# Two-layer trunk with hybrid attention and a routed mixture of experts

A Trainium2 kernel in Tile, and a series of changes to it. Each change is traced through the code, then its result is given.

Each of the two layers ends in an expert stage that adds its results to four `acc` banks `ya`; the experts are packed into eleven groups of 128 slots. For a group, `slots_of` gathers tokens with one-hot matmuls, `front` runs the gate and up products into one `mm` bank, and `back` transposes the activations into `hT`, runs the down products and, except for the last group, scatters them with `combine`. Weight blocks are fetched on the sync queue into 47 numbered places, each a one-slot tag handed out by `Arena` in code order. Tokens beyond an expert's 64 or 32 slots are handled by `rest`, inside a `tc.If` that is scheduled as one unit. Small rotating tags (`t2` with 4 slots, `mm` with 4, `sil` and `sT` with 2, `hT` and `gs` with 1) and the dependencies tracked on them order the engines.

## The inputs

The reference program's inputs, by name, type and shape:

~~~text
x: float32 [1, 256, 1024]
p: float32 [2, 1, 256, 256]
positions: int32 [1, 256]
w_in: float32 [2, 1024, 5704]
diff_lambda: float32 [2, 4, 64]
diff_subln_g: float32 [2, 128]
w_branch_diff: float32 [2, 512, 1024]
w_branch_dsa: float32 [2, 512, 1024]
w_out: float32 [2, 1024, 1024]
ln1_g: float32 [2, 1024]
ln1_b: float32 [2, 1024]
w_route_group: float32 [2, 1024, 4]
b_route_group: float32 [2, 4]
w_route_expert: float32 [2, 1024, 32]
b_route_expert: float32 [2, 32]
w_exp_gate: float32 [2, 4, 8, 1024, 256]
w_exp_up: float32 [2, 4, 8, 1024, 256]
w_exp_down: float32 [2, 4, 8, 256, 1024]
w_ple: float32 [2, 256, 1024]
w_ple_gate: float32 [2, 1024, 1024]
ln2_g: float32 [2, 1024]
ln2_b: float32 [2, 1024]
~~~

## The kernel

This version passes the check below. Parts that the changes do not touch are left out, as marked.

~~~python
import math
from contextlib import ExitStack
import numpy as np
import concourse.bass as bass
import concourse.tile as tile
from concourse import mybir
from concourse.bass import ds
from concourse._compat import with_exitstack
F32 = mybir.dt.float32
F32R = mybir.dt.float32r
BF16 = mybir.dt.bfloat16
F16 = mybir.dt.float16
I32 = mybir.dt.int32
AF = mybir.ActivationFunctionType
OP = mybir.AluOpType
AX = mybir.AxisListType
PSUM = bass.MemoryType.PSUM
D = 1024
S = 256
DEPTH = 2
P = 128
KT = D // P
TT = S // P
HD = 64
ROT = 16
HALF = 8
THETA = 500000.0
TOPK = 64
NG, EPG = 4, 8
NE = NG * EPG
FE = 256
PLE = 256
EPS = 1e-5
NEG = -1e30
GONE = -3e38
TAKEN = -3.2e38
ALPHA = (2 * DEPTH) ** 0.25
FAR = 1000.0
NFIX = 6
NBIG = 12
SEC = ["iq", "sq", "sk", "sv", "dq", "dk", "dv", "ga0", "ga1", "gb0", "gb1"]
N_IN = 4 * len(SEC)
O_BR = N_IN
O_OUT = O_BR + 8
O_PLE = O_OUT + 8
O_PLG = O_PLE + 2
O_EXP = O_PLG + 8
N_SLOT = O_EXP + 6 * NE
class Arena:
    def __init__(self, n):
        self.n, self.clock, self.low = n, 0, n
        self.free_at = {b: b - n for b in range(n)}
    def take(self, load, young):
        assert self.free_at, "the arena is full"
        order = sorted(self.free_at, key=self.free_at.get)
        b = order[0] if load else order[max(0, len(order) - 1 - young)]
        del self.free_at[b]
        self.low = min(self.low, len(self.free_at))
        return b
    def give(self, b):
        self.clock += 1
        assert b not in self.free_at
        self.free_at[b] = self.clock
@with_exitstack
def tile_hybrid_trunk(ctx: ExitStack, tc: tile.TileContext, x_in, xT_in, pT_in, pos_in, ws, wik, wrt, lnv,
                      brt, lamv, sublnv, out, places=47, t2b=4, young=4, gsb=1, hTb=1, silb=2, nring=5, early=(4, 5, 6), nahead=4, apart=8, npre=36, wA=1, wB=1, wC=1, wD=1, wE=3, inorder=2, e0=3, e1=3,  nearly_=0, peng_=1, ifat=3, im=0, df=0, dh=15, nol=0, diag=1, rpool='0000', lastemb=1, lastat=6, pre_if=(4,5), npair=6, fh=False, fg=0, order=(0,1,2,6,3,7,4,8,5,9,10), engs=None, nemb=1, nwarm=9, nfine=2, nah=4, o1=False, o2=False, o3=True, o4=True, order2=True, pa=2, pb=7, f1=True):
    nc = tc.nc
    V, A, G = nc.vector, nc.scalar, nc.gpsimd
    class Tensor:
        last = None
        def matmul(self, *a, **k):
            self.last = nc.tensor.matmul(*a, **k)
        def transpose(self, *a, **k):
            self.last = nc.tensor.transpose(*a, **k)
    PE = Tensor()
    def behind(*instructions):
        c = ExitStack()
        for i in instructions:
            if i is not None:
                c.enter_context(tc.issue_after(i.ins))
        return c
    def in_turn():
        return tc.issue_after(PE.last.ins)
    cp = ctx.enter_context(tc.tile_pool(name="cp", bufs=1))
    wk = ctx.enter_context(tc.tile_pool(name="wk", bufs=2))
    ps = ctx.enter_context(tc.tile_pool(name="ps", bufs=4, space=PSUM))
    cnt = [0]
    def nm(s):
        cnt[0] += 1
        return f"{s}_{cnt[0]}"
    def acc():
        return ps.tile([P, 512], F32, tag="acc", bufs=4, name=nm("acc"))
    def bank():
        return ps.tile([P, 512], F32, tag="mm", bufs=4, name=nm("mm"))
    def wt(shape, dt, tag, bufs):
        return wk.tile(shape, dt, tag=tag, bufs=bufs, name=nm(tag))
    arena = Arena(places)
    class Held:
        def __init__(self, shape, dt=F32, load=False, place=None):
            self.b = arena.take(load, young) if place is None else place
            self.t = wk.tile([P, 1024], dt, tag=f"a{self.b}", bufs=1, name=nm("a"))
            if len(shape) == 2:
                names = "a b"
                self.v = self.t[:, :shape[0] * shape[1]].rearrange("p (a b) -> p a b", a=shape[0])
            else:
                self.v = self.t[:, :shape[0]]
        def free(self):
            arena.give(self.b)
    class Gathered:
        def __init__(self, held=True):
            self.h = Held([KT, P]) if held else None
            self.half = [self.h.v[:, 4 * i:4 * i + 4, :] if held else t2([P, 4, P]) for i in range(2)]
        def free(self):
            if self.h:
                self.h.free()
    def free(*hs):
        for h in hs:
            h.free()
    def load(l, i, shape):
        r = Held(shape, load=True)
        nc.sync.dma_start(r.t, ws[l, i])
        return r
    class Split:
        def __init__(self, nb):
            self.hi = [Held([4, S], F32R) for _ in range(nb // 4)]
            self.lo = [Held([4, S], F32R) for _ in range(nb // 4)]
        def get(self, k, t):
            ts = slice(t * P, (t + 1) * P)
            return self.hi[k // 4].v[:, k % 4, ts], self.lo[k // 4].v[:, k % 4, ts]
        def put(self, q, t, src):
            ts = slice(t * P, (t + 1) * P)
            split(self.hi[q].v[:, :, ts], self.lo[q].v[:, :, ts], src)
        def free(self):
            free(*self.hi, *self.lo)
    def t2(shape, dt=F32):
        return wt(shape, dt, "t2", t2b)
    def cuts(shape):
        t, at = t2(shape), [0]
        def cut(*shape, rows=P):
            n = math.prod(shape)
            c = t[:rows, at[0]:at[0] + n]
            at[0] += n
            assert at[0] <= 512
            names = "abc"[:len(shape)]
            return c.rearrange(f"p ({' '.join(names)}) -> p {' '.join(names)}", **dict(zip(names, shape)))
        return cut
    def bcast_load(src, offset, n, t):
        nc.sync.dma_start(t, bass.AP(tensor=src.tensor, offset=src.offset + offset, ap=[[0, P], [1, n]]))
    copied = [None, None]
    def split(hi, lo, src, eng=V):
        copied[0] = A.activation(hi, src, AF.Copy)
        copied[1] = eng.tensor_tensor(lo, src, hi, op=OP.subtract)
    if nwarm:
        z = t2([P, 512], BF16)
        V.memset(z, 0.0)
        b = bank()
        for _ in range(nwarm):
            PE.matmul(b, z[:, :P], z, start=True, stop=True)
        A.activation(wt([P, TT, 1], F32, "rs", 1)[:, 0], z[:, :1], AF.Sin)
    xT = Split(KT)
    ahead, ready = [], []
    nearly, peng = nearly_, peng_
    x0 = [Held([4, S]) for _ in range(2)]
    for k in range(0, KT, 2):
        w = Held([2, 512], load=True)
        ahead.append(w)
        step = 1 if k < nfine else 2
        for i in range(0, 2, step):
            c = slice(k % 4 + i, k % 4 + i + step)
            xv = x0[k // 4].v[:, c, :]
            nc.sync.dma_start(xv, xT_in[:, k + i:k + i + step, :])
            nc.sync.dma_start(w.t[:, i * 512:(i + step) * 512], ws[0, k // 2, :, i * 512:(i + step) * 512])
            split(xT.hi[k // 4].v[:, c, :], xT.lo[k // 4].v[:, c, :], xv)
    free(*x0)
    x = None
    identr = cp.tile([P, P], F32R, name="identr")
    ident = identr.bitcast(F32)
    identb = cp.tile([P, P], BF16, name="identb")
    trib = cp.tile([P, P], BF16, name="trib")
    onesb = cp.tile([P, P], BF16, name="onesb")
    cmb = cp.tile([P, S], BF16, name="cmb")
    iom = cp.tile([P, P], F16, name="iom")
    kbon = cp.tile([P, NE], F32, name="kbon")
    few = cp.tile([P, 8], F32, name="few")
    kid, mhalf, nlams = few[:, 0:2], few[:, 2:6], few[:, 6:6 + DEPTH]
    cs = cp.tile([P, TT, HALF], F32, name="cs")
    sn = cp.tile([P, TT, HALF], F32, name="sn")
    def causal(t):
        return cmb[:, P * (TT - 1 - t):]
    def constants():
# ... lines 191 to 229 left out
        PIF = 3.14159250259
# ... lines 231 to 238 left out
    def factors(lv):
        cut = cuts([P, 512])
        lp, le = cut(DEPTH, 2, HD), cut(DEPTH, 2)
        lvv = lv.v.rearrange("p (l a b d) -> p l a b d", l=DEPTH, a=2, b=2)
        for l in range(DEPTH):
            V.tensor_tensor(lp[:, l], lvv[:, l, :, 0, :], lvv[:, l, :, 1, :], op=OP.mult)
        lv.free()
        V.tensor_reduce(le, lp, axis=AX.X, op=OP.add)
        A.activation(le, le, AF.Exp)
        V.tensor_tensor(nlams, le[:, :, 1], le[:, :, 0], op=OP.subtract)
        for l in range(DEPTH):
            V.tensor_scalar(nlams[:, l:l + 1], nlams[:, l:l + 1], -(0.8 - 0.6 * math.exp(-0.3 * l)), None, op0=OP.add)
    def mm3(o, xs, wh, wl, start, stop):
        PE.matmul(o, xs[0], wh, start=start, stop=False)
        PE.matmul(o, xs[0], wl, start=False, stop=False)
        PE.matmul(o, xs[1], wh, start=False, stop=stop)
    def parts(w, ring=None, eng=V, old=False):
        if ring:
            ring.append(ring.pop(0))
        r = Held([2, 512], F32R, load=old, place=ring[-1] if ring else None)
        split(r.v[:, 0, :], r.v[:, 1, :], w, eng)
        return r
    def proj(l, first, nk, xs, apart=0, ahead=(), ready=()):
        o = [acc() for _ in range(TT)]
        late = []
        def mm(t, kt, w):
            mm3(o[t], xs.get(kt, t), w.v[:, 0, :], w.v[:, 1, :], kt == 0, kt == nk - 1)
        for s in range(nk // 2):
# ... lines 267 to 285 left out
        return o
    def small_T(o, xs, kt, wh, wl):
        hi, lo = xs.hi[kt // 4].v[:, kt % 4, :], xs.lo[kt // 4].v[:, kt % 4, :]
        PE.matmul(o, wh, hi, start=kt == 0, stop=False)
        PE.matmul(o, wl, hi, start=False, stop=False)
        PE.matmul(o, wh, lo, start=False, stop=kt == KT - 1)
    def transpose4(src, xs, q, t):
        b = bank()
        for j in range(4):
            PE.transpose(b[:, j * P:(j + 1) * P], src[:, j * P:(j + 1) * P], ident)
        xs.put(q, t, b.rearrange("p (j q) -> p j q", j=4))
    def wide(i, l):
        r = Held([D])
        nc.sync.dma_start(r.v[0:1], lnv[l, i:i + 1])
        G.partition_broadcast(r.v, r.v[0:1])
        return r
    def halves(x):
        return [[x[t].v[:, h * 512:(h + 1) * 512] for h in range(2)] for t in range(TT)]
    class Norm:
        def __init__(self, z, y, g, b, done, resid=None):
            self.z, self.y, self.g, self.b, self.done, self.resid = z, y, g, b, done, resid
            self.st = wt([P, TT, 2, 6], F32, "st", 1)
            self.mv = wt([P, TT, 2], F32, "mv", 1)
            self.rs = wt([P, TT, 1], F32, "rs", 1)
        def stats(self, t):
            for h in range(2):
                if self.resid:
                    self.resid(t, h)
                V.bn_stats(self.st[:, t, h, :], self.z[t][h])
            V.bn_aggr(self.mv[:, t, :], self.st[:, t])
            V.tensor_scalar(self.rs[:, t], self.mv[:, t, 1:2], EPS, None, op0=OP.add)
            return G.tensor_tensor(self.rs[:, t], self.rs[:, t], mhalf[:, :1], op=OP.pow)
        def apply(self, t, ordered=False):
            i = None
            for h in range(2):
                c = slice(h * 512, (h + 1) * 512)
                y = self.y[t].v[:, c]
                with behind(i if ordered else None):
                    V.scalar_tensor_tensor(y, self.z[t][h], self.mv[:, t, 0:1], self.g[:, c], op0=OP.subtract, op1=OP.mult)
                i = V.scalar_tensor_tensor(y, y, self.rs[:, t], self.b[:, c], op0=OP.mult, op1=OP.add)
                self.done(t, h)
            return i
    def rope(q, nh, E):
        cb = cs[:, :, None, :].to_broadcast([P, TT, nh, HALF])
        sb = sn[:, :, None, :].to_broadcast([P, TT, nh, HALF])
        qa, qb = q[:, :, :, 0:HALF], q[:, :, :, HALF:ROT]
        r = t2([P, 4, TT, 8, HALF])
        E.tensor_tensor(r[:, 0, :, :nh], qa, cb, op=OP.mult)
        E.tensor_tensor(r[:, 1, :, :nh], qb, sb, op=OP.mult)
        E.tensor_tensor(r[:, 2, :, :nh], qb, cb, op=OP.mult)
        E.tensor_tensor(r[:, 3, :, :nh], qa, sb, op=OP.mult)
        E.tensor_tensor(qa, r[:, 0, :, :nh], r[:, 1, :, :nh], op=OP.subtract)
        E.tensor_tensor(qb, r[:, 2, :, :nh], r[:, 3, :, :nh], op=OP.add)
    def heads_T(o, scale, late=False):
        q, qT = Held([TT, 512]), Held([4, S])
        for t in range(TT):
            A.activation(q.v[:, t, :], o[t], AF.Copy)
        rope(q.v.rearrange("p t (h d) -> p t h d", d=HD), 8, V)
        def turned_():
            for t in range(TT):
                b = bank()
                for j in range(4):
                    PE.transpose(b[:, j * P:(j + 1) * P], q.v[:, t, j * P:(j + 1) * P], ident)
                A.activation(qT.v[:, :, t * P:(t + 1) * P], b.rearrange("p (j q) -> p j q", j=4), AF.Copy, scale=scale)
            q.free()
# ... lines 351 to 356 left out
    for l in range(DEPTH):
# ... lines 358 to 435 left out
        def softmax_rows(b, per, nk, sums):
            mx = wt([P, 4], F32, "mx", 4)
            V.tensor_reduce(mx[:, :per], b.rearrange("p (a k) -> p a k", k=nk), axis=AX.X, op=OP.max, negate=True)
            e = t2([P, 512])
            for i in range(per):
                A.activation(e[:, i * nk:(i + 1) * nk], b[:, i * nk:(i + 1) * nk], AF.Exp, bias=mx[:, i:i + 1],
                             accum_out=sums[i])
            return e
        def keys_first(e, n):
            b = bank()
            for j in range(n):
                PE.transpose(b[:, j * P:(j + 1) * P], e[:, j * P:(j + 1) * P], ident)
            eT = t2([P, 512])
            A.activation(eT[:, :n * P], b[:, :n * P], AF.Copy)
            return eT
        def projected_values(o):
            r = Held([TT, 512])
            for t in range(TT):
                A.activation(r.v[:, t, :], o[t], AF.Copy)
            return r
# ... lines 456 to 520 left out
        def gate(h, i):
            g = Held([TT, 512])
            o = proj(l, 28 + 8 * i + 4 * h, KT, xT)
            for t in range(TT):
                A.activation(g.v[:, t, :], o[t], AF.Sigmoid)
            return g
        qs = float(HD ** -0.5)
        index_key()
        def then(o, *qs):
            for q in qs:
                if hasattr(q, "later"):
                    with in_turn():
                        q.later()
            return o
# ... lines 535 to 605 left out
        def add_mix(t, h):
            xv = x[t].v[:, h * 512:(h + 1) * 512]
            V.scalar_tensor_tensor(xv, xv, ALPHA, o[h][t], op0=OP.mult, op1=OP.add)
        wple = {}
        class Embed:
            def __init__(self, q):
                self.q = q
                self.w = [load(l, O_PLG + 2 * q + k4, [4, 256]) for k4 in range(2)]
                if q % 2 == 0:
                    wple[q // 2] = load(l, O_PLE + q // 2, [4, 256])
            def run(self, t):
                self.products(t)
                self.gate()
                self.add(t)
            def products(self, t, some=range(KT + 2)):
                q, ts = self.q, slice(t * P, (t + 1) * P)
                if 0 in some:
                    self.b = bank()
                b = self.b
                for k in some:
                    if k < KT:
                        PE.matmul(b[:, :256], xtT[k // 4].v[:, k % 4, ts], self.w[k // 4].v[:, k % 4, :], start=k == 0,
                                  stop=False)
                    else:
                        PE.matmul(b[:, 256:], pT[:, k - KT, ts], wple[q // 2].v[:, 2 * (q % 2) + k - KT, :], start=False,
                                  stop=k == KT + 1)
            def gate(self):
                b = self.b
                g = wt([P, 256], F32, "sil", silb)
                A.activation(g, b[:, :256], AF.Sigmoid)
                V.tensor_tensor(g, g, b[:, 256:], op=OP.mult)
                e = t2([P, 2, 256], F32R)
                split(e[:, 0, :], e[:, 1, :], g)
                self.e = e
            def add(self, t):
                q, e = self.q, self.e
                yq = ya[t][q // 2][:, (q % 2) * 256:(q % 2 + 1) * 256]
                for i in range(2):
                    PE.matmul(yq, identr, e[:, i, :], start=False, stop=False)
                if t == TT - 1:
                    free(*self.w)
                    if q % 2:
                        wple[q // 2].free()
        xtT = [Held([4, S]) for _ in range(2)]
        logits = bank()
        ya = [[acc() for _ in range(2)] for _ in range(TT)]
        alphai = wt([P, 2 * P], F32, "hT", hTb)[:, :P]
        V.tensor_scalar(alphai, ident, ALPHA, None, op0=OP.mult)
        emb = {0: Embed(0)}
        def turn(t, h):
            b = bank()
            for j in range(4):
                PE.transpose(b[:, j * P:(j + 1) * P], x[t].v[:, h * 512 + j * P:h * 512 + (j + 1) * P], ident)
            A.activation(xtT[h].v[:, :, t * P:(t + 1) * P], b.rearrange("p (j q) -> p j q", j=4), AF.Copy)
        def route(t, some=range(KT)):
            for k in some:
                PE.matmul(logits[:, t * 36:(t + 1) * 36], xtT[k // 4].v[:, k % 4, t * P:(t + 1) * P], wr36.v[:, k, :],
                          start=k == 0, stop=k == KT - 1)
        def residual(t, h):
            PE.matmul(ya[t][h], alphai, x[t].v[:, h * 512:(h + 1) * 512], start=True, stop=False)
        def normed(t, h):
            if t == 0:
                turn(t, h)
            elif h == 0:
                for f in (lambda: residual(0, 0), lambda: route(0), lambda: emb[0].products(0, range(0, wA)),
                          lambda: turn(1, 0)):
                    with in_turn():
                        f()
            else:
                for f in (lambda: emb[0].products(0, range(wA, wB)), lambda: turn(1, 1), lambda: route(1, range(4)),
                          lambda: emb[0].products(0, range(wB, wC)), lambda: route(1, range(4, KT)),
                          lambda: residual(0, 1), lambda: residual(1, 0), lambda: residual(1, 1)):
                    with in_turn():
                        f()
                if wD > wC:
                    with in_turn():
                        emb[0].products(0, range(wC, wD))
        norm = Norm(halves(x), x, lng.v, lnb.v, normed, add_mix)
        for t in range(TT):
            norm.stats(t)
            norm.apply(t, o1 and t == 1)
        free(lng, lnb, wr36)
        lv = logits[:, :TT * 36].rearrange("p (t n) -> p t n", t=TT)
# ... lines 689 to 725 left out
        cw = wt([P, TT, NE], F32, "cw", 1)
        posm = wt([P, TT, NE], F32, "posm", 1)
        def places_of(b, mask, cols):
            n = cols.stop - cols.start
            PE.matmul(b[:, 0:n], trib, mask[:, 0, :], start=True, stop=True)
            PE.matmul(b[:, n:2 * n], onesb, mask[:, 0, :], start=True, stop=False)
            PE.matmul(b[:, n:2 * n], trib, mask[:, 1, :], start=False, stop=True)
            V.scalar_tensor_tensor(posm[:, :, cols], mask, -FAR, b[:, :2 * n].rearrange("p (t e) -> p t e", t=TT),
                                   op0=OP.mult, op1=OP.add)
        groups = [[(r, 2, 64)] for r in range(0, 2 * npair, 2)]
        small = NBIG
        for r in range(2 * npair, NBIG):
            n = min(2, NE - small)
            groups.append([(r, 1, 64)] + ([(small, n, 32)] if n else []))
            small += n
        while small < NE:
            n = min(4, NE - small)
            groups.append([(small, n, 32)])
            small += n
        if order:
            groups = [groups[i] for i in order]
        def experts(gi):
            c = 0
            for r, n, w in groups[gi]:
                for i in range(n):
                    yield r + i, slice(c, c + w)
                    c += w
        def gather(gs, xg, halves=(0, 1)):
            for k4 in halves:
                b = bank()
                for k in range(4):
                    ks = slice((4 * k4 + k) * P, (4 * k4 + k + 1) * P)
                    for t in range(TT):
                        PE.matmul(b[:, k * P:(k + 1) * P], x[t].v[:, ks], gs[:, t, :], start=t == 0, stop=t == TT - 1)
                A.activation(xg.half[k4], b.rearrange("p (k s) -> p k s", k=4), AF.Copy)
        def ways(gs, weights, sT):
            b = bank()
            for t in range(TT):
                PE.transpose(b[:, t * P:(t + 1) * P], gs[:, t, :], ident)
            c = 2 * P
            for w in weights:
                n = w.shape[-1]
                for t in range(TT):
                    PE.matmul(b[:, c:c + n], gs[:, t, :], w[:, t, :], start=t == 0, stop=t == TT - 1)
                c += n
            V.tensor_copy(sT, b[:, :2 * P].rearrange("p (t q) -> p t q", t=TT))
            return b[:, 2 * P:c]
        marked = [None]
        def marks_of(gi):
            gs = wt([P, TT, P], F32, "gs", gsb)
            c = 0
            for r, n, w in groups[gi]:
                marked[0] = V.tensor_tensor(gs[:, :, c:c + n * w].rearrange("p t (e s) -> p t e s", e=n),
                                            iom[:, None, None, :w].to_broadcast([P, TT, n, w]),
                                            posm[:, :, r:r + n, None].to_broadcast([P, TT, n, w]), op=OP.is_equal)
                c += n * w
            return gs
        def ways_of(gi, gs):
            sT = wt([P, TT, P], F32R, "sT", 2)
            bw = ways(gs, [cw[:, :, r:r + n] for r, n, w in groups[gi]], sT)
            wsl = wt([P, 1], F32, "wsl", 3)
            for i, (r, sl) in enumerate(experts(gi)):
                V.tensor_copy(wsl[sl], bw[sl, i:i + 1])
            return sT, wsl
        def slots_of(gi):
            gs, xg = marks_of(gi), Gathered(gi >= fg)
            gather(gs, xg)
            return xg, *ways_of(gi, gs)
        b = bank()
        places = bank()
        with in_turn():
            for t in range(TT):
                PE.matmul(b[:NE, 0:NE], onesb[:, :NE], mkf[:, t, :], start=t == 0, stop=t == TT - 1)
            for t in range(TT):
                PE.matmul(b[:NE, NE:NE + 2], mkf[:, t, :], onesb[:, :2], start=t == 0, stop=t == TT - 1)
        with in_turn():
            places_of(places, mkf[:, :, :NFIX], slice(0, NFIX))
        gs = marks_of(0)
        with tc.issue_after(marked[0].ins):
            e8 = cut(TT, 8)
            V.tensor_scalar(mxr[:, 2, :], m8[:, :, 0], -1.0, None, op0=OP.mult)
# ... lines 807 to 817 left out
            cbf = comb.rearrange("p t g e -> p t (g e)")
            first = Gathered(fh)
            key = cut(NE, rows=NE)
            V.scalar_tensor_tensor(key, b[:NE, 0:NE], float(NE), kbon[:NE], op0=OP.mult, op1=OP.add)
# ... lines 822 to 828 left out
            V.tensor_copy(cw[:, :, :NFIX], cbf[:, :, :NFIX])
        with in_turn():
            emb[0].products(0, range(wD, wE))
        with in_turn():
            gather(gs, first, (0,))
        b = bank()
        with in_turn():
            PE.matmul(b[0:1, 2 * NE:3 * NE], kid[:NE, 0:1], perm, start=True, stop=True)
            PE.matmul(b[0:1, 3 * NE:4 * NE], kcol[:, 0:1], perm, start=True, stop=True)
        ids = wt([1, NE + 1], I32, "ids", 1)
        cmi = ids[:, NE:]
        V.tensor_copy(ids[:, :NE], b[0:1, 2 * NE:3 * NE])
        over = cut(NE, rows=1)
        for c, n in (slice(0, NBIG), 64.0), (slice(NBIG, NE), 32.0):
            V.tensor_scalar(over[:, c], b[0:1, 3 * NE + c.start:3 * NE + c.stop], n, None, op0=OP.subtract)
        with in_turn():
            b2 = bank()
            for t in range(TT):
                PE.transpose(b2[:NE, t * P:(t + 1) * P], cbf[:, t, :], ident)
            combT = wt([P, S], F32, "hT", hTb)[:NE]
            A.activation(combT, b2[:NE, :S], AF.Copy)
        cmx = cut(1, rows=1)
        V.tensor_reduce(cmx, over, axis=AX.X, op=OP.max)
        V.tensor_scalar(cmx, cmx, 0.0, None, op0=OP.max)
        V.tensor_copy(cmi, cmx)
        mks = cut(TT, NE // 2).bitcast(BF16)
        def between():
            with in_turn():
                gather(gs, first, (1,))
            with in_turn():
                for t in range(TT):
                    PE.matmul(b[:, t * NE:(t + 1) * NE], combT[:, t * P:(t + 1) * P], perm, start=True, stop=True)
            with in_turn():
                r = ways_of(0, gs)
            ranked = el4.rearrange("p t g e -> p t (g e)")
            V.tensor_copy(ranked, b[:, :2 * NE].rearrange("p (t e) -> p t e", t=TT))
            V.tensor_scalar(mks, ranked, 0.0, None, op0=OP.is_gt)
            V.tensor_copy(cw[:, :, NFIX:], ranked[:, :, NFIX:])
            return r
        ranks, fetched = {}, {}
        def fetch(r, j):
            if r >= NFIX and r not in ranks:
                ranks[r] = nc.sync.value_load(ids[0:1, r:r + 1], min_val=0, max_val=NE - 1)
            fetched[r, j] = Held([2, 512], load=True)
            if r < NFIX:
                src = ws[l, O_EXP + 6 * r + j]
            else:
                src = ws[l, ds(O_EXP + 6 * ranks[r] + j, 1)].rearrange("o p n -> (o p) n")
            nc.sync.dma_start(fetched[r, j].t, src)
        def weights_of(gi, js):
            for j in js:
                for r, _ in experts(gi):
                    if (r, j) not in fetched:
                        fetch(r, j)
            return [[fetched.pop((r, j)) for r, _ in experts(gi)] for j in js]
        def hidden_act(gu, wsl, sil):
            A.activation(sil, gu[:, :FE], AF.Sigmoid)
            V.scalar_tensor_tensor(sil, sil, wsl, gu[:, :FE], op0=OP.mult, op1=OP.mult)
            V.tensor_tensor(sil, sil, gu[:, FE:], op=OP.mult)
            return sil
        def turned(sil):
            b = bank()
            for f in range(2):
                PE.transpose(b[:, f * P:(f + 1) * P], sil[:, f * P:(f + 1) * P], ident)
            hT = wt([P, 2 * P], F32, "hT", hTb).rearrange("p (f s) -> p f s", f=2)
            A.activation(hT, b[:, :2 * P].rearrange("p (f s) -> p f s", f=2), AF.Copy)
            return hT
        def halves_of(yp):
            y = t2([P, 512], F32R), t2([P, 512], F32R)
            split(*y, yp)
            return y
        def combine(y, sT, h, t, stop=False):
            PE.matmul(ya[t][h], sT[:, t, :], y[0], start=False, stop=False)
            PE.matmul(ya[t][h], sT[:, t, :], y[1], start=False, stop=stop)
        def rest(r, start, chunks):
            er = nc.sync.value_load(ids[0:1, ds(r, 1)], min_val=0, max_val=NE - 1)
            def weights(j):
                w = Held([2, 512])
                nc.sync.dma_start(w.t, ws[l, ds(O_EXP + 6 * er + j, 1)].rearrange("o p n -> (o p) n"))
                return w
            pe_ = wt([P, 2, TT, 1], F32, "ce", 1)
            pe_, ce = pe_[:, 0], pe_[:, 1]
            V.tensor_copy(pe_, posm[:, :, ds(r, 1)])
            V.tensor_copy(ce, cw[:, :, ds(r, 1)])
            for c in range(chunks):
                g1 = wt([P, TT, P], F32, "gs", gsb)
                for t in range(TT):
                    V.tensor_scalar(g1[:, t, :], iom, float(start + P * c), pe_[:, t, :], op0=OP.add, op1=OP.is_equal)
                xg = Gathered()
                gather(g1, xg)
                sT = t2([P, TT, P], F32R)
                bw = ways(g1, [ce], sT)
                wsl = wt([P, 1], F32, "wsl", 3)
                V.tensor_copy(wsl, bw)
                gu = bank()
                for j in range(4):
                    w = weights(j)
                    for k in range(2):
                        kt = 2 * j + k
                        PE.matmul(gu, xg.half[kt // 4][:, kt % 4, :], w.v[:, k, :], start=kt == 0, stop=kt == KT - 1)
                    w.free()
                xg.free()
                hT = turned(hidden_act(gu, wsl, t2([P, FE])))
                yp = [bank() for _ in range(2)]
                for f in range(2):
                    w = weights(4 + f)
                    for h in range(2):
                        PE.matmul(yp[h], hT[:, f, :], w.v[:, h, :], start=f == 0, stop=f == 1)
                    w.free()
                for h in range(2):
                    y = halves_of(yp[h])
                    for t in range(TT):
                        combine(y, sT, h, t)
        for gi in range(len(groups)):
            for j in range(6):
                for r, _ in experts(gi):
                    if r < NFIX:
                        fetch(r, j)
        for q in range(1, 1 + nemb):
            emb[q] = Embed(q)
        def front(gi, xg, sT, wsl, between=None):
            sl = [sl for _, sl in experts(gi)]
            n = len(sl)
            wr = weights_of(gi, range(4))
            gu = bank()
            for kt in range(KT):
                for i in range(n):
                    PE.matmul(gu[sl[i], :], xg.half[kt // 4][:, kt % 4, sl[i]],
                              wr[kt // 2][i].v[:, kt % 2, :], start=kt == 0, stop=kt == KT - 1)
                if kt % 2:
                    free(*wr[kt // 2])
                if kt == KT // 2 - 1 and between:
                    sT, wsl = between()
            xg.free()
            return hidden_act(gu, wsl, wt([P, FE], F32, "sil", silb)), sT
        def back(gi, sil, sT):
            ysplit.clear()
            ysplits.clear()
            sl = [sl for _, sl in experts(gi)]
            n = len(sl)
            wr = weights_of(gi, range(4, 6))
            if gi == last and l < DEPTH - 1:
                ahead.extend(load(l + 1, i, [2, 512]) for i in range(len(ahead), KT // 2))
                ready.extend(parts(r.v[:, k, :], eng=G) for r in ahead[:nearly] for k in range(2))
            hT = turned(sil)
            ys = []
            for h in range(2):
                yp = bank()
                for f in range(2):
                    for i in range(n):
                        PE.matmul(yp[sl[i], :], hT[:, f, sl[i]], wr[f][i].v[:, h, :], start=f == 0, stop=f == 1)
                y = halves_of(yp)
                ysplits.append(copied[0])
                ysplit.append(copied[1])
                ys.append(y)
                for t in range(TT):
                    if gi < last:
                        combine(y, sT, h, t)
            free(*wr[0], *wr[1])
            return ys
        last = len(groups) - 1
        ysplit, ysplits, powers = [], [], []
        with in_turn():
            held = front(0, first, None, None, between)
        others = bank()
        with in_turn():
            places_of(others, mks[:, :, NFIX:], slice(NFIX, NE))
        for gi in range(len(groups)):
            if gi == e1:
                emb[0].products(0, range(wE, KT + 2))
                emb[0].gate()
                emb[0].add(0)
            if gi == e0:
                emb[0].run(1)
            if gi in early:
                q = 1 + early.index(gi)
                if q not in emb:
                    emb[q] = Embed(q)
                emb[q].run(0)
                if q < 3:
                    emb[q].run(1)
            if gi == ifat:
                most = nc.values_load(cmi[0:1, 0:1], min_val=0, max_val=S)
            after = front(gi + 1, *slots_of(gi + 1)) if gi + 1 < len(groups) else None
            if gi == ifat:
                with tc.If(most > 0):
                    with tc.For_i(0, NBIG, 1) as r:
                        rest(r, 64, 2)
                    with tc.For_i(NBIG, NE, 1) as r:
                        rest(r, 32, 1)
            if gi == lastat and (l == DEPTH - 1 or lastemb == 2):
                emb[3].run(1)
            ys, sT = back(gi, *held), held[1]
            held = after
            if gi == last - 1:
                lng, lnb = wide(2, l), wide(3, l)
                xn = [Held([D]) for _ in range(TT)]
                if l < DEPTH - 1:
                    xT = Split(KT)
        free(*xtT)
        def finish(t, h):
            c = slice(h * 512, (h + 1) * 512)
            if l < DEPTH - 1:
                transpose4(xn[t].v[:, c], xT, h, t)
            else:
                nc.sync.dma_start(out[:, t, c], xn[t].v[:, c])
        norm = Norm(ya, xn, lng.v, lnb.v, finish)
        ends = []
        for t in range(TT):
            if t == 1 and l < DEPTH - 1 and lastemb < 2:
                with behind(ends[0] if f1 else None):
                    emb[3].gate()
                emb[3].add(1)
            for h in range(2):
                combine(ys[h], sT, h, t, True)
            if t == 0 and l < DEPTH - 1 and lastemb < 2:
                emb[3].products(1)
            with behind((ysplit[1] if o3 else None) if t == 0 else (copied[1] if order2 else None)):
                power = norm.stats(t)
            ends.append(power)
            ends[t:] = [norm.apply(t, o2)]
            powers.append(power)
        lasts = copied[:]
        if l < DEPTH - 1:
            for k in range(KT):
                with behind(ysplits[min(k, 1)], powers[0] if k >= pa else None, powers[1] if k >= pb else None):
                    ready.append(parts(ahead[k // 2].v[:, k % 2, :], eng=G, old=True))
            free(*ahead)
        free(lng, lnb, *x)
        x = xn
def lay_out(inputs):
# ... lines 1060 to 1064 left out
    off["ga0"], off["ga1"], off["gb0"], off["gb1"] = off["ga"], off["ga"] + 512, off["gb"], off["gb"] + 512
    ws = np.empty((DEPTH, N_SLOT, P, 1024), np.float32)
    wik = np.empty((DEPTH, P, KT, 72), np.float32)
    wrt = np.empty((DEPTH, P, KT, 36), np.float32)
    def rows(w):
        return w.reshape(-1, 2, P, w.shape[-1]).transpose(0, 2, 1, 3).reshape(-1, P, 1024)
    for l in range(DEPTH):
        for i, s in enumerate(SEC):
            ws[l, 4 * i:4 * i + 4] = rows(w_in[l][:, off[s]:off[s] + 512])
        for h in range(2):
            c = slice(h * 512, (h + 1) * 512)
            ws[l, O_BR + 4 * h:O_BR + 4 * h + 2] = rows(f["w_branch_diff"][l][:, c])
            ws[l, O_BR + 4 * h + 2:O_BR + 4 * h + 4] = rows(f["w_branch_dsa"][l][:, c])
# ... lines 1078 to 1081 left out
        e = ws[l, O_EXP:].reshape(NE, 6, P, 1024)
        gu = e[:, :4].reshape(NE, 4, P, 2, 2, FE)
        for j, n in enumerate(("w_exp_gate", "w_exp_up")):
            gu[:, :, :, :, j, :] = f[n][l].reshape(NE, 4, 2, P, FE).transpose(0, 1, 3, 2, 4)
        e[:, 4:] = f["w_exp_down"][l].reshape(NE, 2, P, D)
        wik[l] = w_in[l][:, off["ik"]:off["ik"] + 72].reshape(KT, P, 72).transpose(1, 0, 2)
        wrt[l] = np.concatenate([f["w_route_group"][l], f["w_route_expert"][l]], axis=1).reshape(KT, P, 36).transpose(1, 0, 2)
    return {
        "x_in": np.ascontiguousarray(x.reshape(TT, P, D).transpose(1, 0, 2)),
        "xT_in": np.ascontiguousarray(x.T.reshape(KT, P, S).transpose(1, 0, 2)),
        "pT_in": np.ascontiguousarray(f["p"].reshape(DEPTH, S, 2, P).transpose(0, 3, 2, 1)),
        "pos_in": np.ascontiguousarray(f["positions"].reshape(TT, P).T),
        "ws": ws,
        "wik": wik,
        "wrt": wrt,
        "lnv": np.ascontiguousarray(np.stack([f["ln1_g"], f["ln1_b"], f["ln2_g"], f["ln2_b"]], axis=1)),
        "brt": np.ascontiguousarray(np.concatenate([f["b_route_group"], f["b_route_expert"]], axis=1)),
        "lamv": np.ascontiguousarray(f["diff_lambda"].reshape(DEPTH, 4 * HD)),
        "sublnv": np.ascontiguousarray(f["diff_subln_g"]),
    }
def kernel(**inputs):
    import concourse.bacc as _bacc
    import concourse.tile as _tile
    from concourse import mybir as _mybir
    from concourse.bass_utils import run_bass_kernel_spmd as _run
    nc = _bacc.Bacc("TRN2", target_bir_lowering=False, num_devices=1)
    arrays = lay_out(inputs)
    args = [nc.dram_tensor(n, a.shape, _mybir.dt.from_np(a.dtype), kind="ExternalInput").ap() for n, a in arrays.items()]
    o = nc.dram_tensor("out", (P, TT, D), _mybir.dt.float32, kind="ExternalOutput").ap()
    with _tile.TileContext(nc) as tc:
        tile_hybrid_trunk(tc, *args, o)
    r = _run(nc, [arrays], core_ids=[0])
# ... lines 1114 to 1116 left out
~~~

## The check

Each version is built for the chip and then run in the instruction-level simulator with its race detector on. The run must end, and the outputs must be finite and agree with the reference within bounds. A version can fail by a data race (a PSUM bank conflict among them), a semaphore race, a deadlock, NaN or inf, wrong values, a read of memory that it has not written, or a refusal by the build. The simulator fills memory that was never written with NaN and refuses most reads of bytes that still belong to an earlier tile. Tile gives a tile its slot at its first write; tiles of one tag take their slots in the order in which the code first writes them, while other ready work may be reordered; a deadlock over slots is found when the kernel is built.

## Change 1, to the kernel above

~~~diff
--- before.py
+++ after.py
@@ -750,6 +750,12 @@
                 for i in range(n):
                     yield r + i, slice(c, c + w)
                     c += w
+        def strips(gi):
+            same = len({w for _, _, w in groups[gi]}) == 1
+            for i, (_, sl) in enumerate(experts(gi)):
+                step = sl.stop - sl.start if same else 32
+                for c in range(sl.start, sl.stop, step):
+                    yield i, slice(c, c + step)
         def gather(gs, xg, halves=(0, 1)):
             for k4 in halves:
                 b = bank()
@@ -964,8 +970,6 @@
         def back(gi, sil, sT):
             ysplit.clear()
             ysplits.clear()
-            sl = [sl for _, sl in experts(gi)]
-            n = len(sl)
             wr = weights_of(gi, range(4, 6))
             if gi == last and l < DEPTH - 1:
                 ahead.extend(load(l + 1, i, [2, 512]) for i in range(len(ahead), KT // 2))
@@ -975,8 +979,8 @@
             for h in range(2):
                 yp = bank()
                 for f in range(2):
-                    for i in range(n):
-                        PE.matmul(yp[sl[i], :], hT[:, f, sl[i]], wr[f][i].v[:, h, :], start=f == 0, stop=f == 1)
+                    for i, sl in strips(gi):
+                        PE.matmul(yp[sl, :], hT[:, f, sl], wr[f][i].v[:, h, :], start=f == 0, stop=f == 1)
                 y = halves_of(yp)
                 ysplits.append(copied[0])
                 ysplit.append(copied[1])
@@ -1008,14 +1012,18 @@
                 if q < 3:
                     emb[q].run(1)
             if gi == ifat:
+                for j in pre_if:
+                    for r, _ in experts(gi):
+                        fetch(r, j)
+                if l < DEPTH - 1:
+                    ahead.extend(load(l + 1, i, [2, 512]) for i in range(nah))
                 most = nc.values_load(cmi[0:1, 0:1], min_val=0, max_val=S)
-            after = front(gi + 1, *slots_of(gi + 1)) if gi + 1 < len(groups) else None
-            if gi == ifat:
                 with tc.If(most > 0):
                     with tc.For_i(0, NBIG, 1) as r:
                         rest(r, 64, 2)
                     with tc.For_i(NBIG, NE, 1) as r:
                         rest(r, 32, 1)
+            after = front(gi + 1, *slots_of(gi + 1)) if gi + 1 < len(groups) else None
             if gi == lastat and (l == DEPTH - 1 or lastemb == 2):
                 emb[3].run(1)
             ys, sT = back(gi, *held), held[1]
~~~

The change adds `strips` and uses it for the down-projection in `back`, moves the leftover `tc.If` ahead of `front(gi + 1, ...)`, and prefetches weights and `ahead` loads before it. Two things are to be checked: whether every tile written before the `tc.If` and read after it leaves `rest` the slots it needs, and whether `fetched` and `ahead` each receive every block once, within the arena's free places.

At `gi == 3` the tiles of the small rotating tags written before the `tc.If` and read after it are `sil` and `sT` in `held`, in tags `sil` and `sT`. `rest` takes its own from `t2([P, FE])` and `t2([P, TT, P], F32R)`. Group 2's `hT` was last read by the matmuls of `back(2)`, group 3's `gs` inside `slots_of(3)`, and `ys` of group 2 by `combine`. With `e0=3` and `e1=3`, `emb[0]` finishes above the block, so its bank is read. One `hT`, one `gs`, four `t2` and four `mm` slots are free for `rest`.

`order[3]` is group 6, experts 12 to 15, so `pre_if` fetches 4 × 2 = 8 blocks. `weights_of` fetches only a missing key and pops each one. `ahead` gets blocks 0 to 3, and `range(len(ahead), KT // 2)` in `back` is then `range(4, 4)`. The places are `x` 2, `xtT` 2, `emb[1].w` 2, `wple[0]` 1, 8 down blocks, 4 ahead, and one `xg` and one `w` in `rest`: 21 of 47.

Every group has a single width, so `strips` yields the same slices as `experts`.

Verdict: it passes the check.

Result: the version passed the check.

## Change 2, on top of change 1

This one passes the check and is taken as given; some later changes start from it.

~~~diff
--- before.py
+++ after.py
@@ -953,14 +953,12 @@
         for q in range(1, 1 + nemb):
             emb[q] = Embed(q)
         def front(gi, xg, sT, wsl, between=None):
-            sl = [sl for _, sl in experts(gi)]
-            n = len(sl)
             wr = weights_of(gi, range(4))
             gu = bank()
             for kt in range(KT):
-                for i in range(n):
-                    PE.matmul(gu[sl[i], :], xg.half[kt // 4][:, kt % 4, sl[i]],
-                              wr[kt // 2][i].v[:, kt % 2, :], start=kt == 0, stop=kt == KT - 1)
+                for i, sl in strips(gi):
+                    PE.matmul(gu[sl, :], xg.half[kt // 4][:, kt % 4, sl], wr[kt // 2][i].v[:, kt % 2, :],
+                              start=kt == 0, stop=kt == KT - 1)
                 if kt % 2:
                     free(*wr[kt // 2])
                 if kt == KT // 2 - 1 and between:
~~~

## Change 3, on top of change 2

~~~diff
--- before.py
+++ after.py
@@ -63,7 +63,7 @@
         self.free_at[b] = self.clock
 @with_exitstack
 def tile_hybrid_trunk(ctx: ExitStack, tc: tile.TileContext, x_in, xT_in, pT_in, pos_in, ws, wik, wrt, lnv,
-                      brt, lamv, sublnv, out, places=47, t2b=4, young=4, gsb=1, hTb=1, silb=2, nring=5, early=(4, 5, 6), nahead=4, apart=8, npre=36, wA=1, wB=1, wC=1, wD=1, wE=3, inorder=2, e0=3, e1=3,  nearly_=0, peng_=1, ifat=3, im=0, df=0, dh=15, nol=0, diag=1, rpool='0000', lastemb=1, lastat=6, pre_if=(4,5), npair=6, fh=False, fg=0, order=(0,1,2,6,3,7,4,8,5,9,10), engs=None, nemb=1, nwarm=9, nfine=2, nah=4, o1=False, o2=False, o3=True, o4=True, order2=True, pa=2, pb=7, f1=True):
+                      brt, lamv, sublnv, out, places=47, t2b=4, young=4, gsb=1, hTb=1, silb=2, nring=5, early=(4, 5, 6), nahead=4, apart=8, npre=36, wA=1, wB=1, wC=1, wD=1, wE=3, inorder=2, e0=3, e1=3,  nearly_=0, peng_=1, ifat=10, im=0, df=0, dh=15, nol=0, diag=1, rpool='0000', lastemb=1, lastat=6, pre_if=(4,5), npair=6, fh=False, fg=0, order=(0,1,2,6,3,7,4,8,5,9,10), engs=None, nemb=1, nwarm=9, nfine=2, nah=4, o1=False, o2=False, o3=True, o4=True, order2=True, pa=2, pb=7, f1=True):
     nc = tc.nc
     V, A, G = nc.vector, nc.scalar, nc.gpsimd
     class Tensor:
@@ -750,12 +750,6 @@
                 for i in range(n):
                     yield r + i, slice(c, c + w)
                     c += w
-        def strips(gi):
-            same = len({w for _, _, w in groups[gi]}) == 1
-            for i, (_, sl) in enumerate(experts(gi)):
-                step = sl.stop - sl.start if same else 32
-                for c in range(sl.start, sl.stop, step):
-                    yield i, slice(c, c + step)
         def gather(gs, xg, halves=(0, 1)):
             for k4 in halves:
                 b = bank()
@@ -952,6 +946,10 @@
                         fetch(r, j)
         for q in range(1, 1 + nemb):
             emb[q] = Embed(q)
+        def strips(gi):
+            for i, (_, sl) in enumerate(experts(gi)):
+                for c in range(sl.start, sl.stop, 32):
+                    yield i, slice(c, c + 32)
         def front(gi, xg, sT, wsl, between=None):
             wr = weights_of(gi, range(4))
             gu = bank()
@@ -965,37 +963,32 @@
                     sT, wsl = between()
             xg.free()
             return hidden_act(gu, wsl, wt([P, FE], F32, "sil", silb)), sT
-        def back(gi, sil, sT):
+        def back(gi, hT):
             ysplit.clear()
             ysplits.clear()
             wr = weights_of(gi, range(4, 6))
             if gi == last and l < DEPTH - 1:
                 ahead.extend(load(l + 1, i, [2, 512]) for i in range(len(ahead), KT // 2))
                 ready.extend(parts(r.v[:, k, :], eng=G) for r in ahead[:nearly] for k in range(2))
-            hT = turned(sil)
             ys = []
             for h in range(2):
                 yp = bank()
                 for f in range(2):
                     for i, sl in strips(gi):
                         PE.matmul(yp[sl, :], hT[:, f, sl], wr[f][i].v[:, h, :], start=f == 0, stop=f == 1)
-                y = halves_of(yp)
+                ys.append(halves_of(yp))
                 ysplits.append(copied[0])
                 ysplit.append(copied[1])
-                ys.append(y)
-                for t in range(TT):
-                    if gi < last:
-                        combine(y, sT, h, t)
             free(*wr[0], *wr[1])
             return ys
         last = len(groups) - 1
         ysplit, ysplits, powers = [], [], []
         with in_turn():
-            held = front(0, first, None, None, between)
+            sil, sT = front(0, first, None, None, between)
         others = bank()
         with in_turn():
             places_of(others, mks[:, :, NFIX:], slice(NFIX, NE))
-        for gi in range(len(groups)):
+        def embeds(gi):
             if gi == e1:
                 emb[0].products(0, range(wE, KT + 2))
                 emb[0].gate()
@@ -1009,23 +1002,43 @@
                 emb[q].run(0)
                 if q < 3:
                     emb[q].run(1)
+            if gi == lastat and (l == DEPTH - 1 or lastemb == 2):
+                emb[3].run(1)
+        def leftover():
+            most = nc.values_load(cmi[0:1, 0:1], min_val=0, max_val=S)
+            with tc.If(most > 0):
+                with tc.For_i(0, NBIG, 1) as r:
+                    rest(r, 64, 2)
+                with tc.For_i(NBIG, NE, 1) as r:
+                    rest(r, 32, 1)
+        with in_turn():
+            hT = turned(sil)
+        with in_turn():
+            slots = slots_of(1)
+        for gi in range(len(groups)):
             if gi == ifat:
                 for j in pre_if:
                     for r, _ in experts(gi):
                         fetch(r, j)
                 if l < DEPTH - 1:
                     ahead.extend(load(l + 1, i, [2, 512]) for i in range(nah))
-                most = nc.values_load(cmi[0:1, 0:1], min_val=0, max_val=S)
-                with tc.If(most > 0):
-                    with tc.For_i(0, NBIG, 1) as r:
-                        rest(r, 64, 2)
-                    with tc.For_i(NBIG, NE, 1) as r:
-                        rest(r, 32, 1)
-            after = front(gi + 1, *slots_of(gi + 1)) if gi + 1 < len(groups) else None
-            if gi == lastat and (l == DEPTH - 1 or lastemb == 2):
-                emb[3].run(1)
-            ys, sT = back(gi, *held), held[1]
-            held = after
+                leftover()
+            here = tc.manual_schedule(engines={mybir.EngineType.PE})
+            with here:
+                after = front(gi + 1, *slots) if gi < last else None
+                ys = back(gi, hT)
+                if gi + 2 <= last:
+                    marks, slots = marks_of(gi + 2), Gathered(gi + 2 >= fg)
+                    gather(marks, slots)
+                if gi < last:
+                    hT = turned(after[0])
+                    for h in range(2):
+                        for t in range(TT):
+                            combine(ys[h], sT, h, t)
+                    sT = after[1]
+                embeds(gi)
+                if gi + 2 <= last:
+                    slots = slots, *ways_of(gi + 2, marks)
             if gi == last - 1:
                 lng, lnb = wide(2, l), wide(3, l)
                 xn = [Held([D]) for _ in range(TT)]
~~~

The change restructures the expert loop under `tc.manual_schedule` for PE, computes `hT` and the next slots ahead, cuts all strips to 32, and runs `leftover` at the top of the last pass. Two things are to be checked: whether the `t2` tiles in `ys` are released by `combine` before later tiles need their slots, and whether the `hT` slot is free when `rest` calls `turned`.

`back` now keeps both results of `halves_of(yp)` in `ys`, so a pass holds 2 × 2 = 4 tiles, all of `t2b=4`. After it come `gather` into an arena place, `turned(after[0])` into `hT`, and the four `combine(ys[h], sT, h, t)` calls, which read all four tiles. `embeds(gi)`, the next writer of `t2`, stands after them. The `t2` slots are released in time, also ahead of the last pass.

Tag `hT` has one slot, `hTb=1`. Pass 9 fills it with group 10's tile in `hT = turned(after[0])`. The reader is the down matmul in `ys = back(gi, hT)` of pass 10. With `ifat=10`, `leftover()` stands between the two, and inside its `tc.If` the line `hT = turned(hidden_act(gu, wsl, t2([P, FE])))` asks for a second `hT` tile.

The block cannot start without that slot. The slot is released only after the matmuls of `back`. Those first write `yp` in tag `mm`, behind the `bank()` tiles of `rest` in code order, hence behind the block. One slot, one holder and one waiter close the circle, and the build stops.

Verdict: it deadlocks.

Result: the version deadlocked.

~~~text
DeadlockException: Deadlock detected!
Tile a_1114_5661 (needed by I-5662, InstDMACopy from kernel.py::121) is waiting for a slot of tag 'a3' of pool 'wk' (bufs=1); all of that tag's slots are held by a_277_1487.
Tile a_1117_5681 (needed by I-5682, InstDMACopy from kernel.py::121) is waiting for a slot of tag 'a37' of pool 'wk' (bufs=1); all of that tag's slots are held by a_278_1488.
Tile pT_1176_5956 (needed by I-5957, InstDMACopy from kernel.py::569) is waiting for a slot of tag 'pT' of pool 'wk' (bufs=1); all of that tag's slots are held by pT_276_1485.
Tile hT_848_4315 (needed by I-4233, BassTileConditionalBlock from kernel.py::1009) is waiting for a slot of tag 'hT' of pool 'wk' (bufs=1); all of that tag's slots are held by hT_812_4172.
[cut]
~~~

## Change 4, on top of change 2

~~~diff
--- before.py
+++ after.py
@@ -63,7 +63,7 @@
         self.free_at[b] = self.clock
 @with_exitstack
 def tile_hybrid_trunk(ctx: ExitStack, tc: tile.TileContext, x_in, xT_in, pT_in, pos_in, ws, wik, wrt, lnv,
-                      brt, lamv, sublnv, out, places=47, t2b=4, young=4, gsb=1, hTb=1, silb=2, nring=5, early=(4, 5, 6), nahead=4, apart=8, npre=36, wA=1, wB=1, wC=1, wD=1, wE=3, inorder=2, e0=3, e1=3,  nearly_=0, peng_=1, ifat=3, im=0, df=0, dh=15, nol=0, diag=1, rpool='0000', lastemb=1, lastat=6, pre_if=(4,5), npair=6, fh=False, fg=0, order=(0,1,2,6,3,7,4,8,5,9,10), engs=None, nemb=1, nwarm=9, nfine=2, nah=4, o1=False, o2=False, o3=True, o4=True, order2=True, pa=2, pb=7, f1=True):
+                      brt, lamv, sublnv, out, places=47, t2b=4, young=4, gsb=1, hTb=1, silb=2, nring=5, early=(4, 5, 6), nahead=4, apart=8, npre=36, wA=1, wB=1, wC=1, wD=1, wE=3, inorder=2, e0=3, e1=3,  nearly_=0, peng_=1, ifat=10, im=0, df=0, dh=15, nol=0, diag=1, rpool='0000', lastemb=1, lastat=6, pre_if=(4,5), npair=2, fh=False, fg=0, order=(0,1,10,2,3,4,5,6,7,8,9), engs=None, nemb=1, nwarm=9, nfine=2, nah=4, o1=False, o2=False, o3=True, o4=True, order2=True, pa=2, pb=7, f1=True):
     nc = tc.nc
     V, A, G = nc.vector, nc.scalar, nc.gpsimd
     class Tensor:
@@ -1010,12 +1010,9 @@
                 if q < 3:
                     emb[q].run(1)
             if gi == ifat:
-                for j in pre_if:
-                    for r, _ in experts(gi):
-                        fetch(r, j)
-                if l < DEPTH - 1:
-                    ahead.extend(load(l + 1, i, [2, 512]) for i in range(nah))
                 most = nc.values_load(cmi[0:1, 0:1], min_val=0, max_val=S)
+            after = front(gi + 1, *slots_of(gi + 1)) if gi + 1 < len(groups) else None
+            if gi == ifat:
                 with tc.If(most > 0):
                     with tc.For_i(0, NBIG, 1) as r:
                         rest(r, 64, 2)
~~~

The change regroups the experts with `npair=2` and a new `order`, moves the leftover block to the last pass, adds a second `front` call ahead of it, and drops the prefetches before it. Two things are to be checked: whether the arena has a free place for every `fetch` while the fixed experts' weights wait longer, and whether `strips` gives each 32-row piece of a mixed group its own expert's weights.

Before the loop the places held are `x` 2, `xtT` 2, the fixed experts' 36 blocks, `emb[0].w` 2, `emb[1].w` 2 and `wple[0]` 1: 45 of 47. `front(0)` and `front(1)` return 8 each and `back(0)` 4, leaving 25. Pass 1 now meets group 10, experts 28 to 31, while experts 4 and 5 still hold 12 blocks; `front(2)` adds 16 blocks and one `xg`, giving 42. It returns 17 and `back(1)` 4, so `front(3)` reaches 21 + 8 + 1 = 30. Every `fetch` finds a place.

A mixed group such as `(4, 1, 64)` with `(12, 2, 32)` makes `same` false, so `strips` yields entry 0 for rows 0:32 and 32:64, entry 1 for 64:96 and entry 2 for 96:128. `weights_of` lists experts in that order. The Trainium skill, "PSUM — Partial Sum Buffer", states that a first matmul clears bits only in the quadrants it writes; each strip is one quadrant.

At pass 10, of the small rotating tags, only `sil` and `sT` hold a tile of its group across the `tc.If`; its `hT` is first written in `back(10)`, after the block. `back(9)` has read its `hT`, and `combine` its `ys`.

Verdict: it passes the check.

Result: the version passed the check.

## Change 5, to the kernel above

~~~diff
--- before.py
+++ after.py
@@ -63,7 +63,7 @@
         self.free_at[b] = self.clock
 @with_exitstack
 def tile_hybrid_trunk(ctx: ExitStack, tc: tile.TileContext, x_in, xT_in, pT_in, pos_in, ws, wik, wrt, lnv,
-                      brt, lamv, sublnv, out, places=47, t2b=4, young=4, gsb=1, hTb=1, silb=2, nring=5, early=(4, 5, 6), nahead=4, apart=8, npre=36, wA=1, wB=1, wC=1, wD=1, wE=3, inorder=2, e0=3, e1=3,  nearly_=0, peng_=1, ifat=3, im=0, df=0, dh=15, nol=0, diag=1, rpool='0000', lastemb=1, lastat=6, pre_if=(4,5), npair=6, fh=False, fg=0, order=(0,1,2,6,3,7,4,8,5,9,10), engs=None, nemb=1, nwarm=9, nfine=2, nah=4, o1=False, o2=False, o3=True, o4=True, order2=True, pa=2, pb=7, f1=True):
+                      brt, lamv, sublnv, out, places=47, t2b=4, young=4, gsb=1, hTb=1, silb=2, nring=5, early=(4, 5, 6), nahead=4, apart=8, npre=36, wA=1, wB=1, wC=1, wD=1, wE=3, inorder=2, e0=3, e1=3,  nearly_=0, peng_=1, ifat=10, im=0, df=0, dh=15, nol=0, diag=1, rpool='0000', lastemb=1, lastat=6, pre_if=(4,5), npair=6, fh=False, fg=0, order=(0,1,2,6,3,7,4,8,5,9,10), engs=None, nemb=1, nwarm=9, nfine=2, nah=4, o1=False, o2=False, o3=True, o4=True, order2=True, pa=2, pb=7, f1=True):
     nc = tc.nc
     V, A, G = nc.vector, nc.scalar, nc.gpsimd
     class Tensor:
@@ -1008,14 +1008,18 @@
                 if q < 3:
                     emb[q].run(1)
             if gi == ifat:
+                for j in pre_if:
+                    for r, _ in experts(gi):
+                        fetch(r, j)
+                if l < DEPTH - 1:
+                    ahead.extend(load(l + 1, i, [2, 512]) for i in range(nah))
                 most = nc.values_load(cmi[0:1, 0:1], min_val=0, max_val=S)
-            after = front(gi + 1, *slots_of(gi + 1)) if gi + 1 < len(groups) else None
-            if gi == ifat:
                 with tc.If(most > 0):
                     with tc.For_i(0, NBIG, 1) as r:
                         rest(r, 64, 2)
                     with tc.For_i(NBIG, NE, 1) as r:
                         rest(r, 32, 1)
+            after = front(gi + 1, *slots_of(gi + 1)) if gi + 1 < len(groups) else None
             if gi == lastat and (l == DEPTH - 1 or lastemb == 2):
                 emb[3].run(1)
             ys, sT = back(gi, *held), held[1]
~~~

The change sets `ifat=10`, places the leftover `tc.If` before the `front` call, and fetches the last group's down weights and the next layer's `ahead` blocks before it. Two things are to be checked: whether `sil` and `sT`, held across the `tc.If`, leave `rest` every slot it writes, and whether the arena can hold the prefetched blocks beside `xn`, `xT`, `lng`, `lnb` and the tiles of `rest`.

At `gi == 10` the waiting `sil` and `sT` sit in tags `sil` and `sT`. The tags in which `rest` opens tiles are `ce`, `gs`, `mm`, `t2`, `wsl`, `hT` and arena places. Group 10's `gs` was read inside `slots_of(10)` in pass 9, its `wsl` and `gu` by `hidden_act`. `back(9)` wrote and read its own `hT`, and its `combine` calls read all four `t2` tiles. Group 10's `hT` is first written in `back(10)`, after the block. The single `hT` and `gs` slots, four `t2` and four `mm` are all free.

In layer 0 the places held are `x` 2, `xtT` 2, `emb[3].w` 2, `wple[1]` 1, `lng` and `lnb` 2, `xn` 2 and `xT` 4: 15. `order[10]` is four experts, so the fetches add 8, `ahead` adds 4, and `rest` holds one `xg` and one `w`: 29 of 47. Layer 1 needs fewer, with neither `xT` nor `ahead`.

`weights_of` in `back(10)` pops the 8 prefetched keys, and `range(len(ahead), KT // 2)` is `range(4, 4)`. No block is loaded twice.

Verdict: it passes the check.

Result: the version passed the check.

## Change 6, on top of change 2

~~~diff
--- before.py
+++ after.py
@@ -63,7 +63,7 @@
         self.free_at[b] = self.clock
 @with_exitstack
 def tile_hybrid_trunk(ctx: ExitStack, tc: tile.TileContext, x_in, xT_in, pT_in, pos_in, ws, wik, wrt, lnv,
-                      brt, lamv, sublnv, out, places=47, t2b=4, young=4, gsb=1, hTb=1, silb=2, nring=5, early=(4, 5, 6), nahead=4, apart=8, npre=36, wA=1, wB=1, wC=1, wD=1, wE=3, inorder=2, e0=3, e1=3,  nearly_=0, peng_=1, ifat=3, im=0, df=0, dh=15, nol=0, diag=1, rpool='0000', lastemb=1, lastat=6, pre_if=(4,5), npair=6, fh=False, fg=0, order=(0,1,2,6,3,7,4,8,5,9,10), engs=None, nemb=1, nwarm=9, nfine=2, nah=4, o1=False, o2=False, o3=True, o4=True, order2=True, pa=2, pb=7, f1=True):
+                      brt, lamv, sublnv, out, places=47, t2b=4, young=4, gsb=1, hTb=1, silb=2, nring=5, early=(4, 5, 6), nahead=4, apart=8, npre=36, wA=1, wB=1, wC=1, wD=1, wE=3, inorder=2, e0=2, e1=2,  nearly_=0, peng_=1, ifat=3, im=0, df=0, dh=15, nol=0, diag=1, rpool='0000', lastemb=1, lastat=6, pre_if=(4,5), npair=6, fh=False, fg=0, order=(0,1,2,6,3,7,4,8,5,9,10), engs=None, nemb=1, nwarm=9, nfine=2, nah=4, o1=False, o2=False, o3=True, o4=True, order2=True, pa=2, pb=7, f1=True):
     nc = tc.nc
     V, A, G = nc.vector, nc.scalar, nc.gpsimd
     class Tensor:
@@ -750,12 +750,6 @@
                 for i in range(n):
                     yield r + i, slice(c, c + w)
                     c += w
-        def strips(gi):
-            same = len({w for _, _, w in groups[gi]}) == 1
-            for i, (_, sl) in enumerate(experts(gi)):
-                step = sl.stop - sl.start if same else 32
-                for c in range(sl.start, sl.stop, step):
-                    yield i, slice(c, c + step)
         def gather(gs, xg, halves=(0, 1)):
             for k4 in halves:
                 b = bank()
@@ -952,6 +946,10 @@
                         fetch(r, j)
         for q in range(1, 1 + nemb):
             emb[q] = Embed(q)
+        def strips(gi):
+            for i, (_, sl) in enumerate(experts(gi)):
+                for c in range(sl.start, sl.stop, 32):
+                    yield i, slice(c, c + 32)
         def front(gi, xg, sT, wsl, between=None):
             wr = weights_of(gi, range(4))
             gu = bank()
@@ -965,37 +963,32 @@
                     sT, wsl = between()
             xg.free()
             return hidden_act(gu, wsl, wt([P, FE], F32, "sil", silb)), sT
-        def back(gi, sil, sT):
+        def back(gi, hT):
             ysplit.clear()
             ysplits.clear()
             wr = weights_of(gi, range(4, 6))
             if gi == last and l < DEPTH - 1:
                 ahead.extend(load(l + 1, i, [2, 512]) for i in range(len(ahead), KT // 2))
                 ready.extend(parts(r.v[:, k, :], eng=G) for r in ahead[:nearly] for k in range(2))
-            hT = turned(sil)
             ys = []
             for h in range(2):
                 yp = bank()
                 for f in range(2):
                     for i, sl in strips(gi):
                         PE.matmul(yp[sl, :], hT[:, f, sl], wr[f][i].v[:, h, :], start=f == 0, stop=f == 1)
-                y = halves_of(yp)
+                ys.append(halves_of(yp))
                 ysplits.append(copied[0])
                 ysplit.append(copied[1])
-                ys.append(y)
-                for t in range(TT):
-                    if gi < last:
-                        combine(y, sT, h, t)
             free(*wr[0], *wr[1])
             return ys
         last = len(groups) - 1
         ysplit, ysplits, powers = [], [], []
         with in_turn():
-            held = front(0, first, None, None, between)
+            sil, sT = front(0, first, None, None, between)
         others = bank()
         with in_turn():
             places_of(others, mks[:, :, NFIX:], slice(NFIX, NE))
-        for gi in range(len(groups)):
+        def embeds(gi):
             if gi == e1:
                 emb[0].products(0, range(wE, KT + 2))
                 emb[0].gate()
@@ -1009,23 +1002,40 @@
                 emb[q].run(0)
                 if q < 3:
                     emb[q].run(1)
-            if gi == ifat:
-                for j in pre_if:
-                    for r, _ in experts(gi):
-                        fetch(r, j)
-                if l < DEPTH - 1:
-                    ahead.extend(load(l + 1, i, [2, 512]) for i in range(nah))
-                most = nc.values_load(cmi[0:1, 0:1], min_val=0, max_val=S)
-                with tc.If(most > 0):
-                    with tc.For_i(0, NBIG, 1) as r:
-                        rest(r, 64, 2)
-                    with tc.For_i(NBIG, NE, 1) as r:
-                        rest(r, 32, 1)
-            after = front(gi + 1, *slots_of(gi + 1)) if gi + 1 < len(groups) else None
             if gi == lastat and (l == DEPTH - 1 or lastemb == 2):
                 emb[3].run(1)
-            ys, sT = back(gi, *held), held[1]
-            held = after
+        def leftover(most):
+            with tc.If(most > 0):
+                with tc.For_i(0, NBIG, 1) as r:
+                    rest(r, 64, 2)
+                with tc.For_i(NBIG, NE, 1) as r:
+                    rest(r, 32, 1)
+        with in_turn():
+            hT = turned(sil)
+        with in_turn():
+            slots = slots_of(1)
+        for gi in range(len(groups)):
+            if gi == ifat:
+                most = nc.values_load(cmi[0:1, 0:1], min_val=0, max_val=S)
+            here = lambda: tc.manual_schedule(engines={mybir.EngineType.PE})
+            with here():
+                after = front(gi + 1, *slots) if gi < last else None
+            if gi == ifat:
+                leftover(most)
+            with here():
+                ys = back(gi, hT)
+                if gi + 2 <= last:
+                    marks, slots = marks_of(gi + 2), Gathered(gi + 2 >= fg)
+                    gather(marks, slots)
+                if gi < last:
+                    hT = turned(after[0])
+                    for h in range(2):
+                        for t in range(TT):
+                            combine(ys[h], sT, h, t)
+                    sT = after[1]
+                embeds(gi)
+                if gi + 2 <= last:
+                    slots = slots, *ways_of(gi + 2, marks)
             if gi == last - 1:
                 lng, lnb = wide(2, l), wide(3, l)
                 xn = [Held([D]) for _ in range(TT)]
~~~

The change restructures the expert loop into PE `tc.manual_schedule` blocks, computes `hT` and slots ahead, cuts strips to 32, sets `e0` and `e1` to 2, and runs `leftover` between `front` and `back`. Two things are to be checked: whether `rest` can obtain the `hT` slot while `back` has yet to read its `hT`, and whether the fixed PE order frees each `mm` bank before its next use.

Tag `hT` has `hTb=1`. In pass 2, `hT = turned(after[0])` writes group 3's activations into that slot, and they are read by `PE.matmul(yp[sl, :], hT[:, f, sl], wr[f][i].v[:, h, :], start=f == 0, stop=f == 1)` in `back(3)`. With `ifat=3`, `leftover(most)` stands between `front(4)` and `back(3)`. Its `rest` calls `turned` as well, which requests another `hT` tile.

The `tc.If` is one scheduled unit and waits for the slot. The slot waits for the matmuls of `back(3)`. Those first write `yp` in tag `mm`, whose tiles are first written in code order, and the `bank()` tiles of `rest` come before `yp`. So `back(3)` waits for the `tc.If`: one slot, one holder, one waiter.

The `mm` banks do not add to this. `gu` is read by `hidden_act`, `yp` by `halves_of`, gather banks and those of `turned` by ACT copies, and those of `ways` by `V.tensor_copy`. With `e0=2` and `e1=2` the bank of `emb[0]` is read in pass 2, so four are free at the block. The circle over `hT` remains, and the build cannot schedule the kernel.

Verdict: it deadlocks.

Result: the version deadlocked.

~~~text
DeadlockException: Deadlock detected!
Tile a_1114_5694 (needed by I-5695, InstDMACopy from kernel.py::121) is waiting for a slot of tag 'a3' of pool 'wk' (bufs=1); all of that tag's slots are held by a_277_1487.
Tile a_1117_5714 (needed by I-5715, InstDMACopy from kernel.py::121) is waiting for a slot of tag 'a37' of pool 'wk' (bufs=1); all of that tag's slots are held by a_278_1488.
Tile pT_1176_5989 (needed by I-5990, InstDMACopy from kernel.py::569) is waiting for a slot of tag 'pT' of pool 'wk' (bufs=1); all of that tag's slots are held by pT_276_1485.
Tile a_772_3971 (needed by I-3972, InstDMACopy from kernel.py::121) is waiting for a slot of tag 'a30' of pool 'wk' (bufs=1); all of that tag's slots are held by a_459_2308.
[cut]
~~~
